# A change to a kernel

A Trainium2 kernel in Tile. Each change is traced through the code before it is run; then its result is given, and at the end why.

## The reference

~~~python
import jax, jax.numpy as jnp
from jax import lax
import numpy as np
D_MODEL = 1024
BATCH = 1
SEQ = 512
DEPTH = 1
N_ATTN_HEADS = 8
HEAD_DIM = 64
ATTN_WIDTH = N_ATTN_HEADS * HEAD_DIM
POOL_WIDTH = D_MODEL - ATTN_WIDTH
POOL_WINDOWS = (2, 4, 8, 16)
N_POOL_GROUPS = len(POOL_WINDOWS)
POOL_GROUP = POOL_WIDTH // N_POOL_GROUPS
IN_WIDTH = 3 * ATTN_WIDTH + POOL_WIDTH
MOBA_BLOCK = 256
MOBA_TOPK = 3
QUERY_CHUNK = 32
D_FF = 4 * D_MODEL
EPS = 1e-6
kernel_name = "hymba_moba_pool_sqrelu_block"
def _alibi_slopes(n_heads):
    return jnp.asarray(2.0 ** (-8.0 * np.arange(1, n_heads + 1) / n_heads), dtype=jnp.float32)
def rms_norm(x, g):
    xf = x.astype(jnp.float32)
    y = xf * lax.rsqrt(jnp.mean(xf * xf, axis=-1, keepdims=True) + EPS)
    return (y * g.astype(jnp.float32)).astype(x.dtype)
def moba_attention(q, k, v):
    B, H, S, Dh = q.shape
    nb = -(-S // MOBA_BLOCK)
    pad = nb * MOBA_BLOCK - S
    kp = jnp.pad(k, ((0, 0), (0, 0), (0, pad), (0, 0)))
    vp = jnp.pad(v, ((0, 0), (0, 0), (0, pad), (0, 0)))
    kb = kp.reshape(B, H, nb, MOBA_BLOCK, Dh)
    vb = vp.reshape(B, H, nb, MOBA_BLOCK, Dh)
    slopes = _alibi_slopes(H)
    scale = HEAD_DIM ** -0.5
    counts = jnp.asarray(np.clip(S - np.arange(nb) * MOBA_BLOCK, 1, MOBA_BLOCK), dtype=jnp.float32)
    kmean = kb.astype(jnp.float32).sum(axis=3) / counts[:, None]
    pos = jnp.arange(S)
    qblk = pos // MOBA_BLOCK
    gate = jnp.einsum('bhtd,bhnd->bhtn', q.astype(jnp.float32), kmean)
    past = jnp.arange(nb)[None, :] < qblk[:, None]
    gate = jnp.where(past[None, None], gate, -jnp.inf)
    n_sel = max(1, min(MOBA_TOPK, nb - 1))
    _, sel = lax.top_k(gate, n_sel)
    sel_valid = jnp.arange(n_sel)[None, :] < qblk[:, None]
    nc = S // QUERY_CHUNK
    qc = q.reshape(B, H, nc, QUERY_CHUNK, Dh).transpose(2, 0, 1, 3, 4)
    selc = sel.reshape(B, H, nc, QUERY_CHUNK, n_sel).transpose(2, 0, 1, 3, 4)
    validc = sel_valid.reshape(nc, QUERY_CHUNK, n_sel)
    bi = jnp.arange(B)[:, None, None, None]
    hi = jnp.arange(H)[None, :, None, None]
    blk_off = jnp.arange(MOBA_BLOCK)
    def chunk(args):
        c, q_c, sel_c, valid_c = args
        t = c * QUERY_CHUNK + jnp.arange(QUERY_CHUNK)
        own = t[0] // MOBA_BLOCK
        k_own = lax.dynamic_index_in_dim(kb, own, axis=2, keepdims=False)
        v_own = lax.dynamic_index_in_dim(vb, own, axis=2, keepdims=False)
        s_own = own * MOBA_BLOCK + blk_off
        sc_own = jnp.einsum('bhtd,bhsd->bhts', q_c, k_own).astype(jnp.float32) * scale
        dist_own = (t[:, None] - s_own[None, :]).astype(jnp.float32)
        sc_own = sc_own - slopes[:, None, None] * dist_own[None]
        sc_own = jnp.where((s_own[None, :] <= t[:, None])[None, None], sc_own, -jnp.inf)
        k_sel = kb[bi, hi, sel_c]
        v_sel = vb[bi, hi, sel_c]
        s_sel = sel_c[..., None] * MOBA_BLOCK + blk_off
        sc_sel = jnp.einsum('bhtd,bhtrsd->bhtrs', q_c, k_sel).astype(jnp.float32) * scale
        dist_sel = (t[None, None, :, None, None] - s_sel).astype(jnp.float32)
        sc_sel = sc_sel - slopes[None, :, None, None, None] * dist_sel
        sc_sel = jnp.where(valid_c[None, None, :, :, None], sc_sel, -jnp.inf)
        scores = jnp.concatenate(
            [sc_own, sc_sel.reshape(B, H, QUERY_CHUNK, n_sel * MOBA_BLOCK)], axis=-1)
        p = jax.nn.softmax(scores, axis=-1)
        p_own = p[..., :MOBA_BLOCK].astype(v.dtype)
        p_sel = p[..., MOBA_BLOCK:].reshape(B, H, QUERY_CHUNK, n_sel, MOBA_BLOCK).astype(v.dtype)
        out = (jnp.einsum('bhts,bhsd->bhtd', p_own, v_own)
               + jnp.einsum('bhtrs,bhtrsd->bhtd', p_sel, v_sel))
        return out.astype(q.dtype)
    out = lax.map(chunk, (jnp.arange(nc), qc, selc, validc))
    return out.transpose(1, 2, 0, 3, 4).reshape(B, H, S, Dh)
def multiscale_pool(u, w_pool, pool_scale):
    B, S, _ = u.shape
    ug = u.astype(jnp.float32).reshape(B, S, N_POOL_GROUPS, POOL_GROUP)
    cs = jnp.cumsum(ug, axis=1)
    pos = jnp.arange(S)
    outs = []
    for g, w in enumerate(POOL_WINDOWS):
        c = cs[:, :, g]
        prev = jnp.pad(c, ((0, 0), (w, 0), (0, 0)))[:, :S]
        cnt = jnp.minimum(pos + 1, w).astype(jnp.float32)[None, :, None]
        outs.append((c - prev) / cnt - ug[:, :, g])
    mixed = jnp.stack(outs, axis=2)
    y = jnp.einsum('bsgc,gcd->bsgd', mixed, w_pool.astype(jnp.float32))
    y = y.reshape(B, S, POOL_WIDTH) * pool_scale.astype(jnp.float32)
    return y.astype(u.dtype)
def setup_inputs(seed: int = 0) -> dict:
    key = jax.random.key(seed)
    ks = jax.random.split(key, 12)
    f32 = jnp.float32
    x = jax.random.normal(ks[0], (BATCH, SEQ, D_MODEL), f32)
    norm_mix = 1.0 + 0.02 * jax.random.normal(ks[1], (DEPTH, D_MODEL), f32)
    w_in = jax.random.normal(ks[2], (DEPTH, D_MODEL, IN_WIDTH), f32) * D_MODEL ** -0.5
    w_pool = jax.random.normal(ks[3], (DEPTH, N_POOL_GROUPS, POOL_GROUP, POOL_GROUP), f32) * POOL_GROUP ** -0.5
    pool_scale = 1.0 + 0.02 * jax.random.normal(ks[4], (DEPTH, POOL_WIDTH), f32)
    w_out = jax.random.normal(ks[5], (DEPTH, D_MODEL, D_MODEL), f32) * D_MODEL ** -0.5
    norm_mlp = 1.0 + 0.02 * jax.random.normal(ks[6], (DEPTH, D_MODEL), f32)
    w_up = jax.random.normal(ks[7], (DEPTH, D_MODEL, D_FF), f32) * D_MODEL ** -0.5
    w_down = jax.random.normal(ks[8], (DEPTH, D_FF, D_MODEL), f32) * D_FF ** -0.5
    norm_final = 1.0 + 0.02 * jax.random.normal(ks[9], (D_MODEL,), f32)
    return {"x": x, "norm_mix": norm_mix, "w_in": w_in, "w_pool": w_pool,
            "pool_scale": pool_scale, "w_out": w_out, "norm_mlp": norm_mlp,
            "w_up": w_up, "w_down": w_down, "norm_final": norm_final}
def reference(x, norm_mix, w_in, w_pool, pool_scale, w_out, norm_mlp, w_up, w_down, norm_final):
    B, S, _ = x.shape
    for l in range(DEPTH):
        h = rms_norm(x, norm_mix[l])
        proj = h @ w_in[l]
        q, k, v, u = jnp.split(proj, [ATTN_WIDTH, 2 * ATTN_WIDTH, 3 * ATTN_WIDTH], axis=-1)
        to_heads = lambda t: t.reshape(B, S, N_ATTN_HEADS, HEAD_DIM).transpose(0, 2, 1, 3)
        a = moba_attention(to_heads(q), to_heads(k), to_heads(v))
        a = a.transpose(0, 2, 1, 3).reshape(B, S, ATTN_WIDTH)
        p = multiscale_pool(u, w_pool[l], pool_scale[l])
        x = x + jnp.concatenate([a, p], axis=-1) @ w_out[l]
        h = rms_norm(x, norm_mlp[l])
        x = x + jnp.square(jax.nn.relu(h @ w_up[l])) @ w_down[l]
    return rms_norm(x, norm_final)
_drawn_inputs = setup_inputs
def setup_inputs(seed=0):
    import zlib
    import numpy as np
    out = dict(_drawn_inputs(seed))
    spreads = {}
    factors = {'norm_mix': 4.136, 'pool_scale': 13.818, 'norm_mlp': 10.974, 'norm_final': 8.157}
    for name, (base, spread) in spreads.items():
        noise = np.random.default_rng([zlib.crc32(name.encode()), seed]).standard_normal(out[name].shape)
        drawn = base * np.exp(spread * noise) if base else spread * noise
        out[name] = __import__('jax').numpy.asarray(drawn.astype(out[name].dtype))
    for name, factor in factors.items():
        out[name] = (out[name] * factor).astype(out[name].dtype)
    return out
~~~

## The kernel

This version passes the check below.

~~~python
from contextlib import ExitStack
import concourse.bass as bass
import concourse.tile as tile
from concourse import mybir
from concourse.masks import make_identity
from concourse._compat import with_exitstack
F32 = mybir.dt.float32
F32R = mybir.dt.float32r
AF = mybir.ActivationFunctionType
ALU = mybir.AluOpType
PSUM = bass.MemoryType.PSUM
P = 128
D = 1024
T = 512
NT = T // P
KD = D // P
DFF = 4096
NF = DFF // P
NH = 8
HD = 64
AW = NH * HD
NPAIR = NH // 2
WINDOWS = (2, 4, 8, 16)
PAD = 16
EPS = 1e-6
BIG = 3.0e38
LAST = 4
LAST_AT = (8, 10, 11, 13)
HALVED = 3
WARM = 11
RAW = 3
PAIRS = 14
def in_program_order(tc):
    last = {}
    for i in tc.nc.cur_bb.bb.instructions:
        if i.engine in last:
            tc.add_manual_dep(i, last[i.engine].name,
                              mybir.DependencyInfo(mybir.DependencyClass.NoSync, mybir.DependencyReason.DATA),
                              reason="program order")
        last[i.engine] = i
@with_exitstack
def hybrid_block(
    ctx: ExitStack,
    tc: tile.TileContext,
    x: bass.AP,
    norm_mix: bass.AP,
    w_in: bass.AP,
    w_pool: bass.AP,
    pool_scale: bass.AP,
    w_out: bass.AP,
    norm_mlp: bass.AP,
    w_up: bass.AP,
    w_down: bass.AP,
    norm_final: bass.AP,
    out: bass.AP,
):
    nc = tc.nc
    def as32(t):
        return t.bitcast(F32)
    def tok(t):
        return slice(t * P, (t + 1) * P)
    HALF = (slice(0, 512), slice(512, 1024))
    const = ctx.enter_context(tc.tile_pool(name="const", bufs=1))
    small = ctx.enter_context(tc.tile_pool(name="small", bufs=2))
    wp = ctx.enter_context(tc.tile_pool(name="wp", bufs=4))
    xp = ctx.enter_context(tc.tile_pool(name="xp", bufs=1))
    hp = ctx.enter_context(tc.tile_pool(name="hp", bufs=2))
    ps = ctx.enter_context(tc.tile_pool(name="ps", bufs=8, space=PSUM))
    def bank():
        return ps.tile([P, 512], F32, tag="bank", name="bank")
    w_in_v = w_in[0].rearrange("(kd p) f -> p kd f", p=P)
    w_up_v = w_up[0].rearrange("(kd p) f -> p kd f", p=P)
    def cols_of(view, c):
        return view[:, :, c:c + P], [KD, P]
    def rows_of(w, c):
        return w[0, c * P:(c + 1) * P, :], [D]
    PCH = (7, 6, 5, 4)
    chunks = [cols_of(w_in_v, 0), cols_of(w_in_v, AW), cols_of(w_in_v, 3 * AW + 3 * P)]
    for i in range(1, NPAIR):
        chunks += [cols_of(w_in_v, c) for c in (i * P, 3 * AW + (3 - i) * P, AW + i * P)]
    chunks += [rows_of(w_out, c) for c in PCH + (0, 1, 2, 3)]
    chunks += [cols_of(w_up_v, f * P) for f in range(NF)]
    scr = ctx.enter_context(tc.tile_pool(name="scr", bufs=1, space=bass.MemoryType.DRAM))
    t2_t1l = [scr.tile([P, D], F32, tag=f"ta{p}", name=f"ta{p}") for p in range(PAIRS)]
    t3_t1h = [scr.tile([P, D], F32, tag=f"tb{p}", name=f"tb{p}") for p in range(PAIRS)]
    steps = [(0, p, k) for p in range(PAIRS) for k in range(2)]
    for p in range(PAIRS):
        steps.append((1, p, 1))
        if p in LAST_AT:
            steps.append((2, LAST_AT.index(p), 0))
    LEFT, RIGHT = HALF
    def rows(f, cols=slice(None)):
        return w_down[0, f * P:(f + 1) * P, cols]
    for sweep, p, k in steps:
        if sweep == 2:
            parts = [(slice(None), rows(2 * PAIRS + p))]
        elif sweep == 0:
            parts = [(LEFT, rows(2 * p + k, LEFT)), (RIGHT, (t2_t1l, t3_t1h)[k][p][:, LEFT])]
        else:
            parts = [(slice(None), rows(2 * p + 1))]
        chunks.append((parts, [D]))
    raws, more = [], []
    def load():
        if chunks:
            src, shape = chunks.pop(0)
            if more and len(more) % (RAW + 1) == 0:
                raw = more[0].tile([P] + shape, F32, tag="raw", name="raw")
            else:
                raw = wp.tile([P] + shape, F32, tag="raw", name="raw", bufs=RAW)
            if more:
                more.append(None)
            for cols, part in src if isinstance(src, list) else [(slice(None), src)]:
                nc.sync.dma_start(raw[:, cols], part)
            raws.append((raw, shape))
    def split_into(hi, lo, src, sub=None):
        nc.scalar.copy(hi, src)
        (sub or nc.vector).tensor_sub(lo, src, as32(hi))
    def next_split(hi=None, lo=None, sub=None):
        raw, shape = raws.pop(0)
        if hi is None:
            hi = wp.tile([P] + shape, F32R, tag="whi", name="whi")
            lo = wp.tile([P] + shape, F32R, tag="wlo", name="wlo")
        split_into(hi, lo, raw, sub)
        load()
        return hi, lo
    ready = []
    def prefetch(n, sub=None):
        for _ in range(n):
            ready.append(next_split(sub=sub))
    x_t = [xp.tile([P, D], F32, tag=f"x{t}", name=f"x{t}") for t in range(NT)]
    for cols in HALF:
        nc.sync.dma_start(x_t[0][:, cols], x[0, tok(0), cols])
    def bcast_row(src):
        t = const.tile([P, D], F32, tag="grow", name="grow")
        nc.sync.dma_start(t, bass.AP(tensor=src.tensor, offset=src.offset, ap=[[0, P], [1, D]]))
        return t
    g_row = const.tile([1, D], F32, tag="grow", name="g_row")
    nc.scalar.dma_start(g_row, norm_mix)
    ident = const.tile([P, P], F32, name="ident")
    make_identity(nc, ident)
    mhalf = const.tile([P, 1], F32, name="mhalf")
    nc.vector.memset(mhalf, -0.5)
    ones = const.tile([1, P], F32, name="ones")
    nc.vector.memset(ones, 1.0)
    nc.scalar.activation(small.tile([P, 1], F32, tag="ms", name="warm"), mhalf, AF.Square)
    warm = bank()
    for _ in range(WARM):
        nc.tensor.transpose(warm[:, :P], ident, ident)
    g_mix = [bank() for _ in HALF]
    for k, cols in enumerate(HALF):
        nc.tensor.matmul(g_mix[k], lhsT=ones, rhs=g_row[:, cols], start=True, stop=True)
    def mm3(acc, a, b, first, last):
        nc.tensor.matmul(acc, lhsT=a[0], rhs=b[0], start=first, stop=False)
        nc.tensor.matmul(acc, lhsT=a[0], rhs=b[1], start=False, stop=False)
        nc.tensor.matmul(acc, lhsT=a[1], rhs=b[0], start=False, stop=last)
    def squares(src, dump, ss, k):
        nc.scalar.activation(dump, src, AF.Square, scale=1.0 / 32, accum_out=ss[:, k:k + 1])
    def mean_of(ss):
        ms = small.tile([P, 1], F32, tag="ms", name="ms")
        nc.vector.scalar_tensor_tensor(ms, ss[:, 0:1], EPS, ss[:, 1:2], op0=ALU.add, op1=ALU.add)
        return ms
    def rsqrt(ms):
        rstd = small.tile([P, 1], F32, tag="rstd", name="rstd")
        nc.gpsimd.tensor_tensor(rstd, ms, mhalf, op=ALU.pow)
        return rstd
    def turn_half(src):
        tp = bank()
        for j in range(4):
            nc.tensor.transpose(tp[:, tok(j)], src[:, tok(j)], ident)
        return tp
    def blocks(tp):
        return tp.rearrange("p (j c) -> p j c", c=P)
    mix = ExitStack()
    cp = mix.enter_context(tc.tile_pool(name="cp", bufs=1, reuse_waits="tile"))
    cat_h = [cp.tile([P, T], F32R, tag=f"ch{c}", name=f"ch{c}") for c in range(KD)]
    cat_l = [cp.tile([P, T], F32R, tag=f"cl{c}", name=f"cl{c}") for c in range(KD)]
    v_s = cp.tile([P, NT, NPAIR, 4, HD], F32R, name="v_s")
    def v_split(t, acc):
        split_into(v_s[:, t, :, 0:4:3, :], v_s[:, t, :, 1:3, :], acc.rearrange("p (i j d) -> p i j d", j=2, d=HD))
    h_h = [hp.tile([P, KD // 2, T], F32R, tag="hh", name="hh") for _ in range(2)]
    h_l = [hp.tile([P, KD // 2, T], F32R, tag="hl", name="hl") for _ in range(2)]
    def hT(kd, sl=slice(None)):
        return h_h[kd // 4][:, kd % 4, sl], h_l[kd // 4][:, kd % 4, sl]
    with tc.tile_pool(name="s1", bufs=1, reuse_waits="tile") as s1:
        wv_raw = []
        def wv_load():
            j = len(wv_raw)
            wv_raw.append(s1.tile([P, 2, AW], F32, tag=f"wvr{j}", name=f"wvr{j}"))
            nc.sync.dma_start(wv_raw[j], w_in_v[:, 2 * j:2 * j + 2, 2 * AW:3 * AW])
        wv_load()
        wv_load()
        nc.sync.dma_start(x_t[1], x[0, tok(1), :])
        wv_load()
        wv_load()
        for t in (2, 3):
            nc.sync.dma_start(x_t[t], x[0, tok(t), :])
        for _ in range(RAW):
            load()
        wv_h = [s1.tile([P, AW], F32R, tag=f"wvh{kd}", name=f"wvh{kd}") for kd in range(KD)]
        wv_l = [s1.tile([P, AW], F32R, tag=f"wvl{kd}", name=f"wvl{kd}") for kd in range(KD)]
        def wv_hi(copy, *kds):
            for kd in kds:
                copy(wv_h[kd], wv_raw[kd // 2][:, kd % 2, :])
        def wv_lo(eng, *kds):
            for kd in kds:
                eng.tensor_sub(wv_l[kd], wv_raw[kd // 2][:, kd % 2, :], as32(wv_h[kd]))
        def stats(t):
            xn = s1.tile([P, D], F32, tag="xn", name="xn", bufs=2)
            ss = small.tile([P, 3], F32, tag="ss", name="ss")
            for k, cols in enumerate(HALF):
                squares(x_t[t][:, cols], xn[:, cols], ss, k)
            return xn, rsqrt(mean_of(ss))
        def normed(t, xn, rstd, halves=(0, 1)):
            for k in halves:
                nc.vector.scalar_tensor_tensor(xn[:, HALF[k]], x_t[t][:, HALF[k]], rstd, g_mix[k], op0=ALU.mult,
                                               op1=ALU.mult)
        def turned_hi(t, tps, halves=(0, 1)):
            for k in halves:
                nc.scalar.copy(h_h[k][:, :, tok(t)], blocks(tps[k]))
        def turned_lo(t, tps, halves=(0, 1)):
            for k in halves:
                nc.vector.tensor_sub(h_l[k][:, :, tok(t)], blocks(tps[k]), as32(h_h[k][:, :, tok(t)]))
        def values(t, acc, kds, order=("hh", "lh", "hl")):
            for n, pq in enumerate(order):
                for kd in kds:
                    a = hT(kd, tok(t))["hl".index(pq[0])]
                    w = (wv_h, wv_l)["hl".index(pq[1])][kd]
                    nc.tensor.matmul(acc, lhsT=a, rhs=w, start=n == 0 and kd == 0, stop=n == 2 and kd == KD - 1)
        xn, rstd = stats(0)
        normed(0, xn, rstd, (0,))
        wv_hi(nc.vector.tensor_copy, 0, 1)
        normed(0, xn, rstd, (1,))
        tps = [turn_half(xn[:, cols]) for cols in HALF]
        wv_hi(nc.scalar.copy, 2)
        turned_hi(0, tps)
        wv_lo(nc.vector, 0)
        wv_lo(nc.gpsimd, 1)
        turned_lo(0, tps)
        accs = [bank() for _ in range(2)]
        values(0, accs[0], (0, 1), ("hh", "hl", "lh"))
        wv_hi(nc.scalar.copy, 3)
        wv_lo(nc.vector, 2)
        wv_lo(nc.gpsimd, 3)
        values(0, accs[0], (2, 3))
        xn, rstd = stats(1)
        wv_hi(nc.scalar.copy, 4, 5)
        wv_lo(nc.gpsimd, 4)
        normed(1, xn, rstd, (0,))
        wv_lo(nc.vector, 5)
        normed(1, xn, rstd, (1,))
        values(0, accs[0], (4, 5))
        wv_hi(nc.scalar.copy, 6, 7)
        wv_lo(nc.vector, 6)
        wv_lo(nc.gpsimd, 7)
        tps = [turn_half(xn[:, cols]) for cols in HALF]
        turned_hi(1, tps)
        turned_lo(1, tps)
        values(0, accs[0], (6, 7))
        for t in range(1, NT):
            if t + 1 < NT:
                xn, rstd = stats(t + 1)
                normed(t + 1, xn, rstd)
                accs.append(bank())
            v_split(t - 1, accs[t - 1])
            for kds in ((0, 1), (2, 3), (4, 5)):
                values(t, accs[t], kds)
            if t + 1 < NT:
                tps = [turn_half(xn[:, cols]) for cols in HALF]
                turned_hi(t + 1, tps)
                turned_lo(t + 1, tps)
            values(t, accs[t], (6, 7))
            prefetch(1)
        v_split(t, accs[t])
    attn = ExitStack()
    pp = attn.enter_context(tc.tile_pool(name="pp", bufs=2, reuse_waits="tile"))
    early = ExitStack()
    at = early.enter_context(tc.tile_pool(name="at", bufs=2, reuse_waits="tile"))
    dist = at.tile([P, T], F32, tag="dist", name="dist", bufs=1)
    nc.gpsimd.iota(dist, pattern=[[-1, T]], base=T - P, channel_multiplier=1,
                   allow_small_or_imprecise_dtypes=True)
    nc.gpsimd.affine_select(dist, dist, pattern=[[-1, T]], compare_op=ALU.is_ge, fill=BIG,
                            base=T - P, channel_multiplier=1)
    psc = const.tile([P, 4], F32, name="psc")
    nc.sync.dma_start(psc, pool_scale[0].rearrange("(g p) -> p g", p=P))
    rc = const.tile([P, 4, PAD], F32, name="rc")
    nc.gpsimd.iota(rc, pattern=[[0, 4], [1, PAD]], base=1, channel_multiplier=0,
                   allow_small_or_imprecise_dtypes=True)
    for g, w in enumerate(WINDOWS):
        nc.vector.tensor_scalar_min(rc[:, g, :], rc[:, g, :], float(w))
    nc.vector.reciprocal(rc, rc)
    def tables(i):
        tabs = []
        for j in range(2):
            tabs.append(at.tile([P, T], F32, tag="tab", name="tab"))
            nc.gpsimd.tensor_scalar_mul(tabs[j], dist, 2.0 ** (-8.0 * (2 * i + j + 1) / NH))
        return tabs
    def project():
        w = ready.pop(0)
        acc = bank()
        for kd in range(KD):
            mm3(acc, (w[0][:, kd, :], w[1][:, kd, :]), hT(kd), kd == 0, kd == KD - 1)
        return acc
    PART = ((slice(0, 64), slice(64, 128)), (slice(64, 128), slice(0, 64)))
    def queries(acc):
        heads = []
        for m, o in PART:
            qs = at.tile([P, T], F32R, tag="qs", name="qs")
            nc.scalar.activation(qs[m], acc[m], AF.Copy, scale=-0.125)
            nc.vector.scalar_tensor_tensor(qs[o], acc[m], -0.125, as32(qs[m]), op0=ALU.mult, op1=ALU.subtract)
            heads.append([qs])
        return heads
    def keys(heads, acc):
        for j, (m, o) in enumerate(PART):
            heads[j] += [at.tile([P, T], F32R, tag=k, name=k) for k in ("ka", "kb")]
            nc.scalar.copy(heads[j][1][m], acc[m])
        for j, (m, o) in enumerate(PART):
            ka, kb = heads[j][1:]
            nc.vector.tensor_sub(ka[o], acc[m], as32(ka[m]))
            nc.scalar.copy(kb[o], as32(ka[m]))
        for j, (m, o) in enumerate(PART):
            ka, kb = heads[j][1:]
            nc.vector.tensor_copy(kb[m], as32(ka[o]))
    GROUPS = ((0, 2), (1,), (3,))
    def softmax(heads, tabs):
        probs, sums = [[], []], []
        def scale(n):
            p, w, sm = sums[n]
            rs = small.tile([P, 1], F32, tag="rs", name="rs", bufs=4)
            nc.vector.reciprocal(rs, sm)
            nc.vector.tensor_scalar_mul(p[:, :w], p[:, :w], rs)
        for j in range(2):
            qs, ka, kb = heads[j]
            by_qi = {}
            for group in GROUPS:
                sc, at_col = bank(), 0
                for qi in group:
                    w = (qi + 1) * P
                    by_qi[qi] = sc[:, at_col:at_col + w]
                    at_col += w
                    for n, k in enumerate((ka, kb)):
                        nc.tensor.matmul(by_qi[qi], lhsT=qs[:, tok(qi)], rhs=k[:, :w], start=n == 0, stop=n == 1)
                for qi in group:
                    w = (qi + 1) * P
                    p = pp.tile([P, T], F32, tag="p", name="p", bufs=8)
                    mn = small.tile([P, 1], F32, tag="mn", name="mn", bufs=4)
                    sm = small.tile([P, 1], F32, tag="sm", name="sm", bufs=4)
                    nc.vector.tensor_tensor_reduce(out=p[:, :w], in0=by_qi[qi], in1=tabs[j][:, T - w:], scale=1.0,
                                                   scalar=BIG, op0=ALU.add, op1=ALU.min, accum_out=mn)
                    nc.scalar.activation(p[:, :w], p[:, :w], AF.Exp, scale=-1.0, bias=mn, accum_out=sm)
                    probs[j].append((qi, p))
                    sums.append((p, w, sm))
                    if len(sums) > 2:
                        scale(len(sums) - 3)
        scale(2 * NT - 2)
        scale(2 * NT - 1)
        return probs
    def turn(probs):
        pt_h = pp.tile([P, 13, P], F32R, tag="pth", name="pth")
        pt_l = pp.tile([P, 13, P], F32R, tag="ptl", name="ptl")
        probs = dict(probs)
        for group in GROUPS:
            tp, at_col, parts = bank(), 0, []
            for qi in group:
                w = (qi + 1) * P
                part = tp[:, at_col:at_col + w]
                at_col += w
                for kc in range(qi + 1):
                    nc.tensor.transpose(part[:, tok(kc)], probs[qi][:, tok(kc)], ident)
                bl = slice(qi, 4 * qi + 1, 3)
                parts.append((pt_h[:, bl, :], pt_l[:, bl, :], blocks(part)))
            for hi, lo, src in parts:
                nc.scalar.copy(hi, src)
            for hi, lo, src in parts:
                nc.vector.tensor_sub(lo, src, as32(hi))
        return pt_h, pt_l
    def attend(h, pt):
        i, j = divmod(h, 2)
        acc = bank()
        for kc in range(NT):
            bl = slice(4 * kc, 3 * kc + NT)
            v = v_s[:, kc, i, 2 * j:2 * j + 2, :].rearrange("p s d -> p (s d)")
            for n in range(2):
                nc.tensor.matmul(acc[:, kc * P:], lhsT=v, rhs=pt[n][:, bl, :], start=kc == 0 and n == 0,
                                 stop=kc == NT - 1 and n == 1)
        m, o = PART[j]
        fix = pp.tile([P, T], F32, tag="p", name="fix", bufs=8)
        nc.scalar.copy(cat_h[i][m], acc[m])
        nc.scalar.copy(fix[m], acc[o])
        nc.vector.tensor_sub(cat_l[i][m], acc[m], as32(cat_h[i][m]))
        def add_fix(eng):
            eng.tensor_tensor(cat_l[i][m], as32(cat_l[i][m]), fix[m], op=ALU.add)
        return add_fix
    def pool_sum(g, acc):
        n = PAD + T
        u = at.tile([P, n], F32, tag="u", name="u", bufs=1)
        nc.gpsimd.memset(u[:, :PAD], 0.0)
        nc.scalar.copy(u[:, PAD:], acc)
        wpl = at.tile([P, P], F32, tag="wpl", name="wpl", bufs=1)
        nc.sync.dma_start(wpl, w_pool[0, g])
        s, lo, step = u, 0, 1
        while step < WINDOWS[g]:
            nxt = at.tile([P, n], F32, tag="us", name="us")
            lo += step
            nc.gpsimd.tensor_tensor(nxt[:, lo:], s[:, lo:], s[:, lo - step:n - step], op=ALU.add)
            s, step = nxt, 2 * step
        return u, s, wpl
    def pool_mix(g, u, s, wpl):
        mx = at.tile([P, PAD + T], F32, tag="us", name="mx")
        nc.vector.scalar_tensor_tensor(mx[:, PAD:], s[:, PAD:], 1.0 / WINDOWS[g], u[:, PAD:], op0=ALU.mult,
                                       op1=ALU.subtract)
        nc.vector.tensor_mul(mx[:, :PAD], s[:, PAD:2 * PAD], rc[:, g, :])
        nc.vector.tensor_sub(mx[:, PAD:2 * PAD], mx[:, :PAD], u[:, PAD:2 * PAD])
        m_s = [at.tile([P, T], F32R, tag=f"mx{k}", name=f"mx{k}") for k in "hl"]
        w_s = [at.tile([P, P], F32R, tag=f"wpl{k}", name=f"wpl{k}") for k in "hl"]
        split_into(*m_s, mx[:, PAD:])
        split_into(*w_s, wpl)
        return w_s, m_s
    def pool_out(g, w_s, m_s):
        y = bank()
        mm3(y, w_s, m_s, True, True)
        c = 4 + g
        nc.scalar.activation(cat_h[c], y, AF.Copy, scale=psc[:, g:g + 1])
        nc.vector.scalar_tensor_tensor(cat_l[c], y, psc[:, g:g + 1], as32(cat_h[c]), op0=ALU.mult,
                                       op1=ALU.subtract)
    def out_tile(t, cs, ws, last_late, done=None):
        accs = [bank() for _ in HALF]
        def products(half, ns):
            for n in ns:
                c, w = cs[n], ws[n]
                mm3(accs[half], (cat_h[c][:, tok(t)], cat_l[c][:, tok(t)]),
                    (w[0][:, HALF[half]], w[1][:, HALF[half]]), n == 0, n == len(cs) - 1)
        if last_late:
            for half in range(2):
                products(half, range(3))
        for half in range(2):
            products(half, range(3 if last_late else 0, 4))
            nc.vector.tensor_add(x_t[t][:, HALF[half]], accs[half], x_t[t][:, HALF[half]])
            if done is not None:
                done(half)
    tabs = tables(0)
    heads = queries(project())
    prefetch(1)
    acc = project()
    keys(heads, acc)
    prefetch(1)
    acc = project()
    sums = pool_sum(3, acc)
    probs = softmax(heads, tabs)
    prefetch(1)
    for i in range(NPAIR - 1):
        g = 3 - i
        mean = pool_mix(g, *sums)
        acc = project()
        heads = queries(acc)
        prefetch(1)
        acc = project()
        sums = pool_sum(g - 1, acc)
        tabs = tables(i + 1)
        pt = [turn(p) for p in probs]
        prefetch(1, nc.vector if i < NPAIR - 2 else nc.gpsimd)
        acc = project()
        if i < NPAIR - 2:
            prefetch(1)
        else:
            prefetch(1, nc.gpsimd)
            before, mean = mean, pool_mix(0, *sums)
        keys(heads, acc)
        fixes = [attend(2 * i + j, pt[j]) for j in range(2)]
        pool_out(g, *(mean if i < NPAIR - 2 else before))
        if i == NPAIR - 2:
            pool_out(0, *mean)
            prefetch(1, nc.gpsimd)
        for fix in fixes:
            fix(nc.gpsimd)
        probs = softmax(heads, tabs)
    wo = [ready.pop(0) for _ in range(4)]
    g_mlp = bcast_row(norm_mlp)
    early.close()
    wa_pool = attn.enter_context(tc.tile_pool(name="wa", bufs=1, reuse_waits="tile"))
    wa = []
    def wa_split():
        c = len(wa)
        wa.append(next_split(wa_pool.tile([P, D], F32R, tag=f"wah{c}", name=f"wah{c}"),
                             wa_pool.tile([P, D], F32R, tag=f"wal{c}", name=f"wal{c}")))
    for t in range(NT):
        if t == NT // 2:
            pt = [turn(p) for p in probs]
        out_tile(t, PCH, wo, t == 0)
        wa_split()
    for j in range(2):
        attend(2 * (NPAIR - 1) + j, pt[j])(nc.vector)
    prefetch(2)
    h2_h = [hp.tile([P, KD // 2, T], F32R, tag="hh", name="hh") for _ in range(2)]
    h2_l = [hp.tile([P, KD // 2, T], F32R, tag="hl", name="hl") for _ in range(2)]
    def normed2(t, rstd):
        out = []
        for cols in HALF:
            xg = pp.tile([P, T], F32, tag="p", name="xg", bufs=8)
            nc.vector.scalar_tensor_tensor(xg, x_t[t][:, cols], rstd, g_mlp[:, cols], op0=ALU.mult, op1=ALU.mult)
            out.append(xg)
        return out
    def turn2(t, xg):
        for half in range(2):
            tp = turn_half(xg[half])
            split_into(h2_h[half][:, :, tok(t)], h2_l[half][:, :, tok(t)], blocks(tp))
    def h2T(kd, sl=slice(None)):
        return h2_h[kd // 4][:, kd % 4, sl], h2_l[kd // 4][:, kd % 4, sl]
    def up(acc, w, sl=slice(None)):
        for kd in range(KD):
            mm3(acc, (w[0][:, kd, :], w[1][:, kd, :]), h2T(kd, sl), kd == 0, kd == KD - 1)
    before = None
    for t in range(NT):
        ss = small.tile([P, 3], F32, tag="ss", name="ss")
        def done(half):
            squares(x_t[t][:, HALF[half]], pp.tile([P, T], F32, tag="p", name="sq", bufs=8), ss, half)
        out_tile(t, range(4), wa, t == 0, done)
        rstd = rsqrt(mean_of(ss))
        if before is not None:
            turn2(t - 1, before)
        before = normed2(t, rstd)
        if t == 0:
            prefetch(HALVED - 2)
    w_first = [ready.pop(0) for _ in range(HALVED)]
    first = []
    for n, w in enumerate(w_first):
        if n == HALVED - 1:
            turn2(NT - 1, before)
        first.append([bank(), bank()])
        up(first[-1][0][:, :T // 2], w, slice(0, T // 2))
    prefetch(1)
    attn.close()
    mix.close()
    sp = ctx.enter_context(tc.tile_pool(name="sp", bufs=1, reuse_waits="tile"))
    more += [sp] + [None] * RAW
    load()
    HT = T // 2
    pairs = [ExitStack(), ctx]
    a_p = [None] * PAIRS
    for half in (1, 0):
        ap = pairs[half].enter_context(tc.tile_pool(name=f"ap{half}", bufs=1, reuse_waits="tile"))
        for p in range(half * PAIRS // 2, (half + 1) * PAIRS // 2):
            a_p[p] = ap.tile([P, 6, HT], F32, tag=f"a{p}", name=f"a{p}")
    tsum = {}
    def t_load(p):
        r0, r1 = [sp.tile([P, D], F32R, tag=f"a{k}", name=f"r{k}", bufs=2) for k in "hl"]
        nc.sync.dma_start(as32(r0), rows(2 * p))
        nc.sync.dma_start(as32(r1[:, LEFT]), rows(2 * p + 1, RIGHT))
        tsum[p] = r0, r1
    def t_sums(p):
        r0, r1 = tsum[p]
        (b11, b12), b22 = [as32(r0[:, cols]) for cols in HALF], as32(r1[:, LEFT])
        nc.vector.tensor_add(b22, b22, b12)
        nc.vector.tensor_add(b12, b12, b11)
        nc.vector.tensor_add(b11, b11, b22)
        split_into(r1[:, RIGHT], r0[:, RIGHT], b12)
    def t_store(p):
        r0, r1 = tsum.pop(p)
        nc.sync.dma_start(t2_t1l[p], as32(r0))
        nc.sync.dma_start(t3_t1h[p], as32(r1))
    t1 = {}
    def t1_load(p):
        tile_ = hp.tile([P, 2, 2, T], F32R, tag=f"h{'hl'[p // 2 % 2]}", name="t1")
        for k in range(2):
            nc.sync.dma_start(as32(tile_[:, k, 0, :]), t3_t1h[p + k][:, RIGHT])
            nc.sync.dma_start(as32(tile_[:, k, 1, :]), t2_t1l[p + k][:, RIGHT])
            t1[p + k] = tile_[:, k, 0, :], tile_[:, k, 1, :]
    late = []
    def halves(v):
        return v.rearrange("p (s t) -> p s t", t=HT)
    def sqrelu(f, acc, ks=(0, 1)):
        n = len(ks)
        z = ap.tile([P, T], F32, tag="z", name="z")
        nc.scalar.activation(z[:, :n * HT], acc, AF.Relu)
        if f < 2 * PAIRS:
            at_slots = slice(3, 5) if f % 2 else slice(0, 3, 2)
            if n == 1:
                at_slot = (3 + ks[0]) if f % 2 else 2 * ks[0]
                at_slots = slice(at_slot, at_slot + 1)
            nc.vector.tensor_mul(a_p[f // 2][:, at_slots, :], halves(acc), halves(z[:, :n * HT]))
        else:
            nc.vector.tensor_mul(z, acc, z)
            late.append([sp.tile([P, T], F32R, tag=f"r{k}", name=f"r{k}", bufs=LAST) for k in "hl"])
            if f < NF - 1:
                split_into(*late[-1], z)
        return z
    def a_sums(p):
        a = a_p[p]
        nc.vector.tensor_sub(a[:, 5, :], a[:, 0, :], a[:, 2, :])
        nc.vector.tensor_sub(a[:, 2, :], a[:, 4, :], a[:, 2, :])
        nc.vector.tensor_add(a[:, 1, :], a[:, 0, :], a[:, 2, :])
    def s4(p):
        a = a_p[p]
        nc.vector.tensor_sub(a[:, 1, :], a[:, 3, :], a[:, 1, :])
    def a_split(p, sweep):
        a = a_p[p]
        n = 4 - sweep
        hi, lo = [sp.tile([P, 4, HT], F32R, tag=f"a{k}", name=f"a{k}", bufs=2) for k in "hl"]
        if sweep == 0:
            flat = a.rearrange("p s t -> p (s t)")
            src = bass.AP(tensor=flat.tensor, offset=flat.offset, ap=[flat.ap[0], [4 * HT, 2], [1, 2 * HT]])
            views = [v.rearrange("p (i j) t -> p i (j t)", j=2) for v in (hi, lo)]
        else:
            src = a[:, 1:4, :]
            views = [v[:, :n, :] for v in (hi, lo)]
        split_into(*views, src)
        return hi, lo
    def t4():
        r0, r1 = raws[0][0], raws[1][0]
        nc.vector.tensor_add(r1[:, LEFT], r1[:, LEFT], r0[:, RIGHT])
    w_last = []
    def advance():
        sweep, p, k = steps.pop(0)
        raw, shape = raws.pop(0)
        if sweep == 2:
            hi, lo = [mp.tile([P, D], F32R, tag=f"wl{k}{p}", name=f"wl{k}{p}") for k in "hl"]
            w_last.append((hi, lo))
        else:
            hi = wp.tile([P] + shape, F32R, tag="whi", name="whi")
            lo = wp.tile([P] + shape, F32R, tag="wlo", name="wlo")
            ready.append((hi, lo))
        split_into(hi, lo, raw)
        load()
    t_load(0)
    a_s = []
    for f in range(NF):
        p, odd = divmod(f, 2)
        if odd and p + 1 < PAIRS:
            t_load(p + 1)
        if f < HALVED:
            up(first[f][1][:, :T // 2], w_first[f], slice(T // 2, T))
            for k in range(2):
                sqrelu(f, first[f][k][:, :T // 2], (k,))
        else:
            acc = bank()
            up(acc, ready.pop(0))
            z = sqrelu(f, acc)
        if f < NF - 4:
            prefetch(1)
        else:
            if not odd:
                t4()
            advance()
        if f == 4:
            g_fin = bcast_row(norm_final)
        if odd and p < PAIRS:
            a_sums(p)
            t_sums(p)
        elif not odd and 0 < p <= PAIRS:
            t_store(p - 1)
        if f in (NF - 3, NF - 2):
            a_s.append(a_split(len(a_s), 0))
    banks = [[bank() for _ in range(2)] for _ in range(4)]
    m1, m6, m7, m4 = banks
    def half_of(k):
        return slice(k * P, (k + 1) * P)
    def product(accs, a, s, w, cols, first, last):
        for j in range(2):
            mm3(accs[j], (a[0][:, s, half_of(j)], a[1][:, s, half_of(j)]), (w[0][:, cols], w[1][:, cols]), first, last)
    def x_at(i, j, cols):
        return x_t[2 * i + j][:, HALF[cols]]
    y = [a_p[PAIRS // 2 + k][:, 4:6, :].rearrange("p s t -> p (s t)") for k in range(6)]
    for p in range(PAIRS):
        a, first, last = a_s.pop(0), p == 0, p == PAIRS - 1
        if last:
            s4(0)
            a_s.append(a_split(0, 1))
            s4(1)
        else:
            if steps[0][0] == 0:
                t4()
            if not first:
                a_s.append(a_split(p + 1, 0))
        w = ready.pop(0)
        product(m1, a, 0, w, LEFT, first, last)
        product(m6, a, 1, w, RIGHT, first, last)
        if last:
            for j in range(2):
                nc.scalar.copy(y[j], m1[j])
        advance()
        if last:
            for j in range(2):
                nc.vector.tensor_sub(y[2 + j], m6[j], y[j])
        w = ready.pop(0)
        product(m7, a, 3, w, RIGHT, first, last)
        product(m4, a, 2, w, LEFT, first, False)
        advance()
        if p == 1:
            split_into(*late[-1], z)
        if p % 2 and p < 8:
            t1_load(p - 1)
    for j in range(2):
        nc.vector.tensor_sub(y[4 + j], y[2 + j], m7[j])
    def add_y():
        for j in range(2):
            yield nc.vector.tensor_add(x_at(0, j, 0), x_at(0, j, 0), y[j])
            yield nc.vector.tensor_add(x_at(0, j, 1), x_at(0, j, 1), y[2 + j])
            yield nc.vector.tensor_sub(x_at(1, j, 0), x_at(1, j, 0), y[4 + j])
            yield nc.vector.tensor_add(x_at(1, j, 1), x_at(1, j, 1), y[4 + j])
    m2, m5, m3 = m1, m6, m7
    adds = add_y()
    for p in range(PAIRS):
        a, first, last = a_s.pop(0), p == 0, p == PAIRS - 1
        if p + 2 < PAIRS:
            s4(p + 2)
        for _ in range(2 if 0 < p < 4 else 1):
            if not first:
                next(adds, None)
        if not last:
            a_s.append(a_split(p + 1, 1))
        if p == PAIRS // 2 - 2:
            pairs[0].close()
            mp = ctx.enter_context(tc.tile_pool(name="mp", bufs=1, reuse_waits="tile"))
        w = ready.pop(0)
        product(m2, a, 2, w, LEFT, first, False)
        product(m5, a, 1, t1.pop(p), slice(None), first, last)
        product(m3, a, 0, w, RIGHT, first, False)
        while steps and (steps[0][0] == 2 or steps[0][1] <= p + 3):
            advance()
        if p % 2 and p + 7 < PAIRS:
            t1_load(p + 7)
    for i in range(2):
        for j in range(2):
            nc.vector.tensor_sub(x_at(i, j, 1), x_at(i, j, 1), m5[j])
    accs = [[m1[0], m3[0]], [m1[1], m3[1]], [m4[0], m5[0]], [m4[1], None]]
    def down(acc, r_s, w, t, cols, first, last):
        mm3(acc, (r_s[0][:, tok(t)], r_s[1][:, tok(t)]), (w[0][:, cols], w[1][:, cols]), first, last)
    def residual(acc, t, cols):
        nc.vector.tensor_add(x_t[t][:, cols], acc, x_t[t][:, cols])
    ops = list(zip(late, w_last))
    for t in range(NT):
        parts = [(cols, accs[t][k], (t, k) == (2, 1)) for k, cols in enumerate(HALF)]
        if t == NT - 1:
            parts[1:] = [(slice(512, 832), bank()[:, :320], True), (slice(832, 1024), bank()[:, :192], True)]
        ss = small.tile([P, 3], F32, tag="ss", name="ss")
        o = mp.tile([P, D], F32, tag="o", name="o", bufs=2)
        for k, (cols, acc, fresh) in enumerate(parts):
            for n, op in enumerate(ops):
                down(acc, *op, t, cols, fresh and n == 0, n == LAST - 1)
            residual(acc, t, cols)
            sq = mp.tile([P, T], F32, tag="sq", name="sq", bufs=1)
            squares(x_t[t][:, cols], sq[:, :cols.stop - cols.start], ss, k)
            eng = nc.gpsimd if t == NT - 1 and k < 2 else nc.vector
            eng.tensor_tensor(o[:, cols], x_t[t][:, cols], g_fin[:, cols], op=ALU.mult)
            if k == 1 and len(parts) == 3:
                nc.gpsimd.tensor_tensor(ss[:, 0:1], ss[:, 0:1], ss[:, 1:2], op=ALU.add)
        if len(parts) == 3:
            ms = mean_of(ss[:, 0:3:2])
        else:
            ms = mean_of(ss)
        rstd = rsqrt(ms)
        nc.scalar.activation(o[:, HALF[0]], o[:, HALF[0]], AF.Copy, scale=rstd)
        nc.vector.tensor_scalar_mul(o[:, HALF[1]], o[:, HALF[1]], rstd)
        for k, q in ((1, nc.sync), (0, nc.scalar)):
            q.dma_start(out[0, tok(t), HALF[k]], o[:, HALF[k]])
    in_program_order(tc)
_INS = ["x", "norm_mix", "w_in", "w_pool", "pool_scale", "w_out", "norm_mlp", "w_up", "w_down", "norm_final"]
_OUTS = [((1, T, D), "float32")]
def kernel(**inputs):
    import numpy as _np
    import concourse.bacc as _bacc
    import concourse.tile as _tile
    from concourse import mybir as _mybir
    from concourse.bass_utils import run_bass_kernel_spmd as _run
    nc = _bacc.Bacc("TRN2", target_bir_lowering=False, num_devices=1, dynamic_dma_scratch_size=1024)
    arrays, args = {}, []
    for name in _INS:
        a = _np.ascontiguousarray(inputs[name])
        arrays[f"in_{name}_dram"] = a
        args.append(nc.dram_tensor(f"in_{name}_dram", a.shape, _mybir.dt.from_np(a.dtype), kind="ExternalInput").ap())
    for i, (shape, dtype) in enumerate(_OUTS):
        dt = _mybir.dt.from_np(_np.dtype(dtype))
        args.append(nc.dram_tensor(f"out_{i}_dram", shape, dt, kind="ExternalOutput").ap())
    with _tile.TileContext(nc) as tc:
        hybrid_block(tc, *args)
    r = _run(nc, [arrays], core_ids=[0])
    got = tuple(r.results[0][f"out_{i}_dram"] for i in range(len(_OUTS)))
    return got[0]
~~~

## The check

Each version is built for the chip and then run in the instruction-level simulator with its race detector on. The run must end, and the outputs must be finite and agree with the reference within bounds. A version can fail by a data race, a semaphore race, a deadlock, NaN or inf, wrong values, a read of memory that it has not written, or a refusal by the build. The simulator fills memory that was never written with NaN and refuses most reads of bytes that still belong to an earlier tile. Tile gives a tile its slot at its first write; tiles of one tag take their slots in the order in which the code first writes them, while other ready work may be reordered; a deadlock over slots is found when the kernel is built. The race detector takes semaphore waits and drains, with what follows from them, as order. Queue order serves between TensorE's matmuls and transposes, except in the row-tile case below; on another engine it does not order a compute instruction's write after an earlier compute instruction's read, whatever the distance. It also counts as data races, when nothing orders them, two engines on one PSUM bank and 32-partition quadrant, reads included; two matmuls from different row tiles of one tiling mode into one bank and quadrant; and two Pool instructions in which different Q7 cores both read or both write the same 16 partitions, the cores being counted from each operand's start partition. A wait on an engine's compute instruction covers its earlier compute instructions. Most reads of SBUF or PSUM bytes last written under another tensor's name are refused, padding included.

## Change 1, to the kernel above

~~~diff
--- before.py
+++ after.py
@@ -24,12 +24,11 @@
 PAD = 16
 EPS = 1e-6
 BIG = 3.0e38
-LAST = 4
-LAST_AT = (8, 10, 11, 13)
 HALVED = 3
 WARM = 11
 RAW = 3
-PAIRS = 14
+PAIRS = NF // 2
+ENDING = 4
 def in_program_order(tc):
     last = {}
     for i in tc.nc.cur_bb.bb.instructions:
@@ -84,17 +83,12 @@
     t2_t1l = [scr.tile([P, D], F32, tag=f"ta{p}", name=f"ta{p}") for p in range(PAIRS)]
     t3_t1h = [scr.tile([P, D], F32, tag=f"tb{p}", name=f"tb{p}") for p in range(PAIRS)]
     steps = [(0, p, k) for p in range(PAIRS) for k in range(2)]
-    for p in range(PAIRS):
-        steps.append((1, p, 1))
-        if p in LAST_AT:
-            steps.append((2, LAST_AT.index(p), 0))
+    steps += [(1, p, 1) for p in range(PAIRS)]
     LEFT, RIGHT = HALF
     def rows(f, cols=slice(None)):
         return w_down[0, f * P:(f + 1) * P, cols]
     for sweep, p, k in steps:
-        if sweep == 2:
-            parts = [(slice(None), rows(2 * PAIRS + p))]
-        elif sweep == 0:
+        if sweep == 0:
             parts = [(LEFT, rows(2 * p + k, LEFT)), (RIGHT, (t2_t1l, t3_t1h)[k][p][:, LEFT])]
         else:
             parts = [(slice(None), rows(2 * p + 1))]
@@ -564,25 +558,17 @@
             nc.sync.dma_start(as32(tile_[:, k, 0, :]), t3_t1h[p + k][:, RIGHT])
             nc.sync.dma_start(as32(tile_[:, k, 1, :]), t2_t1l[p + k][:, RIGHT])
             t1[p + k] = tile_[:, k, 0, :], tile_[:, k, 1, :]
-    late = []
     def halves(v):
         return v.rearrange("p (s t) -> p s t", t=HT)
     def sqrelu(f, acc, ks=(0, 1)):
         n = len(ks)
         z = ap.tile([P, T], F32, tag="z", name="z")
         nc.scalar.activation(z[:, :n * HT], acc, AF.Relu)
-        if f < 2 * PAIRS:
-            at_slots = slice(3, 5) if f % 2 else slice(0, 3, 2)
-            if n == 1:
-                at_slot = (3 + ks[0]) if f % 2 else 2 * ks[0]
-                at_slots = slice(at_slot, at_slot + 1)
-            nc.vector.tensor_mul(a_p[f // 2][:, at_slots, :], halves(acc), halves(z[:, :n * HT]))
-        else:
-            nc.vector.tensor_mul(z, acc, z)
-            late.append([sp.tile([P, T], F32R, tag=f"r{k}", name=f"r{k}", bufs=LAST) for k in "hl"])
-            if f < NF - 1:
-                split_into(*late[-1], z)
-        return z
+        at_slots = slice(3, 5) if f % 2 else slice(0, 3, 2)
+        if n == 1:
+            at_slot = (3 + ks[0]) if f % 2 else 2 * ks[0]
+            at_slots = slice(at_slot, at_slot + 1)
+        nc.vector.tensor_mul(a_p[f // 2][:, at_slots, :], halves(acc), halves(z[:, :n * HT]))
     def a_sums(p):
         a = a_p[p]
         nc.vector.tensor_sub(a[:, 5, :], a[:, 0, :], a[:, 2, :])
@@ -594,7 +580,10 @@
     def a_split(p, sweep):
         a = a_p[p]
         n = 4 - sweep
-        hi, lo = [sp.tile([P, 4, HT], F32R, tag=f"a{k}", name=f"a{k}", bufs=2) for k in "hl"]
+        if sweep and p >= PAIRS - ENDING:
+            hi, lo = [mp.tile([P, 3, HT], F32R, tag=f"e{k}", name=f"e{k}", bufs=ENDING) for k in "hl"]
+        else:
+            hi, lo = [sp.tile([P, 4, HT], F32R, tag=f"a{k}", name=f"a{k}", bufs=2) for k in "hl"]
         if sweep == 0:
             flat = a.rearrange("p s t -> p (s t)")
             src = bass.AP(tensor=flat.tensor, offset=flat.offset, ap=[flat.ap[0], [4 * HT, 2], [1, 2 * HT]])
@@ -607,25 +596,23 @@
     def t4():
         r0, r1 = raws[0][0], raws[1][0]
         nc.vector.tensor_add(r1[:, LEFT], r1[:, LEFT], r0[:, RIGHT])
-    w_last = []
     def advance():
-        sweep, p, k = steps.pop(0)
+        steps.pop(0)
         raw, shape = raws.pop(0)
-        if sweep == 2:
-            hi, lo = [mp.tile([P, D], F32R, tag=f"wl{k}{p}", name=f"wl{k}{p}") for k in "hl"]
-            w_last.append((hi, lo))
-        else:
-            hi = wp.tile([P] + shape, F32R, tag="whi", name="whi")
-            lo = wp.tile([P] + shape, F32R, tag="wlo", name="wlo")
-            ready.append((hi, lo))
+        hi = wp.tile([P] + shape, F32R, tag="whi", name="whi")
+        lo = wp.tile([P] + shape, F32R, tag="wlo", name="wlo")
+        ready.append((hi, lo))
         split_into(hi, lo, raw)
         load()
+    sums_at = {1 + p * (NF - 4) // (PAIRS - 1): p for p in range(PAIRS)}
     t_load(0)
     a_s = []
     for f in range(NF):
         p, odd = divmod(f, 2)
-        if odd and p + 1 < PAIRS:
-            t_load(p + 1)
+        if f in sums_at and sums_at[f] + 1 < PAIRS:
+            t_load(sums_at[f] + 1)
+        if f == NF - 1:
+            a_s.append(a_split(1, 0))
         if f < HALVED:
             up(first[f][1][:, :T // 2], w_first[f], slice(T // 2, T))
             for k in range(2):
@@ -633,7 +620,7 @@
         else:
             acc = bank()
             up(acc, ready.pop(0))
-            z = sqrelu(f, acc)
+            sqrelu(f, acc)
         if f < NF - 4:
             prefetch(1)
         else:
@@ -642,13 +629,14 @@
             advance()
         if f == 4:
             g_fin = bcast_row(norm_final)
-        if odd and p < PAIRS:
+        if odd and p < PAIRS - 1:
             a_sums(p)
-            t_sums(p)
-        elif not odd and 0 < p <= PAIRS:
-            t_store(p - 1)
-        if f in (NF - 3, NF - 2):
-            a_s.append(a_split(len(a_s), 0))
+        if f in sums_at:
+            t_sums(sums_at[f])
+        elif f - 1 in sums_at:
+            t_store(sums_at[f - 1])
+        if f == NF - 2:
+            a_s.append(a_split(0, 0))
     banks = [[bank() for _ in range(2)] for _ in range(4)]
     m1, m6, m7, m4 = banks
     def half_of(k):
@@ -682,10 +670,10 @@
                 nc.vector.tensor_sub(y[2 + j], m6[j], y[j])
         w = ready.pop(0)
         product(m7, a, 3, w, RIGHT, first, last)
-        product(m4, a, 2, w, LEFT, first, False)
+        product(m4, a, 2, w, LEFT, first, last)
         advance()
         if p == 1:
-            split_into(*late[-1], z)
+            a_sums(PAIRS - 1)
         if p % 2 and p < 8:
             t1_load(p - 1)
     for j in range(2):
@@ -694,10 +682,14 @@
         for j in range(2):
             yield nc.vector.tensor_add(x_at(0, j, 0), x_at(0, j, 0), y[j])
             yield nc.vector.tensor_add(x_at(0, j, 1), x_at(0, j, 1), y[2 + j])
+            yield nc.vector.tensor_add(x_at(1, j, 0), m4[j], x_at(1, j, 0))
             yield nc.vector.tensor_sub(x_at(1, j, 0), x_at(1, j, 0), y[4 + j])
             yield nc.vector.tensor_add(x_at(1, j, 1), x_at(1, j, 1), y[4 + j])
+    def one(acc, a, s, j, w, cols, first, last):
+        mm3(acc, (a[0][:, s, half_of(j)], a[1][:, s, half_of(j)]), (w[0][:, cols], w[1][:, cols]), first, last)
     m2, m5, m3 = m1, m6, m7
     adds = add_y()
+    ending = []
     for p in range(PAIRS):
         a, first, last = a_s.pop(0), p == 0, p == PAIRS - 1
         if p + 2 < PAIRS:
@@ -705,41 +697,48 @@
         for _ in range(2 if 0 < p < 4 else 1):
             if not first:
                 next(adds, None)
-        if not last:
+        if p == PAIRS // 2 - 2:
             a_s.append(a_split(p + 1, 1))
-        if p == PAIRS // 2 - 2:
             pairs[0].close()
             mp = ctx.enter_context(tc.tile_pool(name="mp", bufs=1, reuse_waits="tile"))
+        elif not last:
+            a_s.append(a_split(p + 1, 1))
         w = ready.pop(0)
-        product(m2, a, 2, w, LEFT, first, False)
-        product(m5, a, 1, t1.pop(p), slice(None), first, last)
-        product(m3, a, 0, w, RIGHT, first, False)
-        while steps and (steps[0][0] == 2 or steps[0][1] <= p + 3):
+        if p < PAIRS - ENDING:
+            product(m2, a, 2, w, LEFT, first, False)
+            product(m5, a, 1, t1.pop(p), slice(None), first, last)
+            for j in range(2):
+                one(m3[j], a, 0, j, w, RIGHT, first, j == 1 and p == PAIRS - ENDING - 1)
+        else:
+            product(m5, a, 1, t1.pop(p), slice(None), first, last)
+            ending.append((a, w))
+        while steps and steps[0][1] <= p + 3:
             advance()
         if p % 2 and p + 7 < PAIRS:
             t1_load(p + 7)
-    for i in range(2):
+    for i in (1, 0):
         for j in range(2):
             nc.vector.tensor_sub(x_at(i, j, 1), x_at(i, j, 1), m5[j])
-    accs = [[m1[0], m3[0]], [m1[1], m3[1]], [m4[0], m5[0]], [m4[1], None]]
-    def down(acc, r_s, w, t, cols, first, last):
-        mm3(acc, (r_s[0][:, tok(t)], r_s[1][:, tok(t)]), (w[0][:, cols], w[1][:, cols]), first, last)
+    nc.vector.tensor_add(x_at(0, 1, 1), m3[1], x_at(0, 1, 1))
     def residual(acc, t, cols):
         nc.vector.tensor_add(x_t[t][:, cols], acc, x_t[t][:, cols])
-    ops = list(zip(late, w_last))
-    for t in range(NT):
-        parts = [(cols, accs[t][k], (t, k) == (2, 1)) for k, cols in enumerate(HALF)]
-        if t == NT - 1:
-            parts[1:] = [(slice(512, 832), bank()[:, :320], True), (slice(832, 1024), bank()[:, :192], True)]
+    for t in (2, 3, 0, 1):
+        end = t == 1
+        parts = [(cols, None, False) for cols in HALF]
+        if t < 2:
+            parts = [(LEFT, m2[t], False), (RIGHT, m3[t], False)]
+        if end:
+            parts[1:] = [(slice(512, 832), m4[0][:, :320], True), (slice(832, 1024), m4[1][:, :192], True)]
         ss = small.tile([P, 3], F32, tag="ss", name="ss")
         o = mp.tile([P, D], F32, tag="o", name="o", bufs=2)
         for k, (cols, acc, fresh) in enumerate(parts):
-            for n, op in enumerate(ops):
-                down(acc, *op, t, cols, fresh and n == 0, n == LAST - 1)
-            residual(acc, t, cols)
+            if acc is not None:
+                for n, (a, w) in enumerate(ending):
+                    one(acc, a, 0 if k else 2, t, w, cols, fresh and n == 0, n == ENDING - 1)
+                residual(acc, t, cols)
             sq = mp.tile([P, T], F32, tag="sq", name="sq", bufs=1)
             squares(x_t[t][:, cols], sq[:, :cols.stop - cols.start], ss, k)
-            eng = nc.gpsimd if t == NT - 1 and k < 2 else nc.vector
+            eng = nc.gpsimd if end and k < 2 else nc.vector
             eng.tensor_tensor(o[:, cols], x_t[t][:, cols], g_fin[:, cols], op=ALU.mult)
             if k == 1 and len(parts) == 3:
                 nc.gpsimd.tensor_tensor(ss[:, 0:1], ss[:, 0:1], ss[:, 1:2], op=ALU.add)
~~~

### Trace

1. The hunks, in the diff's order.
- Constants: `LAST` and `LAST_AT` go, `PAIRS` is 16, `ENDING = 4`.
- `steps` and chunks: 32 sweep-0 entries and 16 sweep-1 entries; `ta{p}`/`tb{p}` DRAM tiles for p 0 to 15.
- `sqrelu`: always writes `a_p[f // 2]`; the `late` tiles go.
- `a_split`: for sweep 1 and p ≥ 12 it uses tags `eh`/`el` in `mp`.
- `advance`: the sweep-2 branch goes.
- `sums_at` is new and schedules `t_load`, `t_sums` and `t_store`; `a_split(0, 0)` moves to f = 30 and `a_split(1, 0)` to f = 31; `a_sums(15)` moves to the product loop at p = 1.
- m4 is closed in the first sweep and added in `add_y`; the last four pairs of m2 and m3 are deferred to `ending`.
- Final loop: token order 2, 3, 0, 1, with m4's banks reused for t = 1.

2. SBUF space. Each `a_p` tile is 6*256*4 = 6144 bytes, so two more add 12288. Removing the `r` tags (2 tags, 4 buffers, 2048 bytes) frees 16384, so the sum at that point falls by 4096. Later, closing `ap0` releases 8*6144 + 2048 = 51200 bytes. `mp` takes 2*4*3072 + 2*4096 + 2048 = 34816 bytes, which fits in that gap.

3. Does `a_split(p, 1)` name `mp` before it exists? `mp` is made at p = 6, and the first use is `a_split(12, 1)` at p = 11. The name is bound in time. At p = 6, `a_split(7, 1)` reads `a_p[7]` before `pairs[0].close()`, and `s4(8)` touches the other pool. Nothing later reads `a_p[0..7]`.

4. Are the activation sums ready? `a_sums` runs for p 0 to 14 at odd f, and `a_sums(15)` runs in the first product loop at p = 1. `a_split(15, 0)` runs at p = 14, after it. `y` uses `a_p[8..13]`, slots 4:6, written at p = 15, after all their sweep-0 splits. Sweep 1 reads slots 1 to 3 only, so `y` survives.

5. The weight sums schedule, worked out from `1 + p * (NF - 4) // (PAIRS - 1)`, that is 1 + 28p//15:
- p = 0: 1; p = 1: 28//15 = 1, so 2; p = 2: 56//15 = 3, so 4; p = 3: 84//15 = 5, so 6.
- p = 4: 8; p = 5: 10; p = 6: 168//15 = 11, so 12; p = 7: 196//15 = 13, so 14.
- p = 8: 224//15 = 14, so 15; p = 9: 17; p = 10: 19; p = 11: 21; p = 12: 23; p = 13: 25; p = 14: 27; p = 15: 29.

The keys are distinct, so every pair gets `t_sums`. Keys 1, 2 and keys 14, 15 are adjacent.

6. Loads: `t_load(0)` comes before the loop. At f = 1 `t_load(1)` precedes `t_sums(0)`; at f = 2 `t_load(2)` precedes `t_sums(1)`. Every pair is in `tsum` before its sums. With two buffers of `ah`/`al`, pair 2 takes pair 0's slot after `t_sums(0)`, its last printed accessor if nothing stores pair 0. That makes no cycle.

7. Is every pair stored? The lines are `if f in sums_at: t_sums(sums_at[f])` and `elif f - 1 in sums_at: t_store(sums_at[f - 1])`.
- f = 1: in the map, `t_sums(0)`.
- f = 2: in the map, `t_sums(1)`. The `elif` is not reached, although f - 1 = 1 is pair 0's key.
- f = 3: not in the map, `t_store(1)`.
- f = 14: `t_sums(7)`. f = 15: in the map, `t_sums(8)`, and the `elif` is skipped again. f = 16: `t_store(8)`.
- f = 29: `t_sums(15)`; f = 30: `t_store(15)`.

So `t_store(0)` and `t_store(7)` are never called. No other call to `t_store` exists, and `tsum.pop` is only inside it, so entries 0 and 7 stay behind silently with no Python error.

8. Who else writes `ta0`, `tb0`, `ta7` or `tb7`? The only DMAs with `t2_t1l[p]` or `t3_t1h[p]` as destination are the two in `t_store`. Readers exist: the sweep-0 chunks carry `(RIGHT, (t2_t1l, t3_t1h)[k][p][:, LEFT])`, and `load()` issues `nc.sync.dma_start(raw[:, cols], part)` for p = 0, k = 0. `t1_load(0)` also reads the RIGHT halves of `ta0` and `tb0`, and `t1_load(6)` those of pair 7. These scratch tiles are therefore read with no write at all, on every schedule. In the old code even f from 2 to 28 stored p - 1 each time, so all 14 were written.

9. Could the omitted data be harmless? The left half of `ta0` feeds `whi`/`wlo`, then m6 through `w[..RIGHT]`; `t4` and m7 use `tb0`. These products reach the output. NaN would spread, but the first event is the unwritten read itself.

10. The `ah`/`al` rotation at the end: `t_load(15)` is at f = 27, its sums at 29 and its store at 30. `a_split(0, 0)` at f = 30 follows that store and takes pair 14's slot; `a_split(1, 0)` at f = 31 takes pair 15's. No slot cycle appears.

11. PSUM in the ending: m4's banks are read by `add_y` before t = 1 uses them. The generator yields 10 adds: p = 1, 2 and 3 take two each, then p = 4 to 7 take one each, so both m4 reads are issued well before p = 15. The first matmul of each reused bank has `fresh`, hence `start=True`. The Trainium skill's PSUM page says `first_mm` clears the bank's written bits and overwrites, so no old sum is added. m2 and m3 continue with `start=False` in banks whose bits their own groups set. m3[0] and m2 stay open until the final four operands.

12. m5 subtraction and token order: tiles 2 and 3 get m4, `y[4 + j]` and m5 before their output, with no accumulator left to add. Tiles 0 and 1 get m2 and m3 through `residual`. For t = 1 the right half takes m3[1] by the explicit add and the remaining four pairs through m4's banks, 320 + 192 = 512 columns. The algebra closes.

13. Forecast: the space, slots and PSUM reuse hold. The certain fault is the `elif` that drops the stores of pairs 0 and 7. The first fetch of `ta0` should be met as a read of scratch memory that nothing wrote, ahead of any NaN in an output.

Verdict before the run: it reads memory that it has not written, or goes out of bounds (chance of passing: 3 in 100).

### Result

The version produced NaN or inf.

~~~text
NonfiniteError: ta0_75 has 65536 nan elements, 100%
~~~

## Trying a fix

Steps 7 and 8 found it: `t_store(0)` never runs. The message's 65536 NaN elements of `ta0` are its 128 by 512 `LEFT` half, which `load()` fetches. Pair 7 needs the same cure, and each store must precede the `t_load` that reuses its slot.

~~~diff
--- before.py
+++ after.py
@@ -610,4 +610,6 @@
     for f in range(NF):
         p, odd = divmod(f, 2)
+        if f - 1 in sums_at:
+            t_store(sums_at[f - 1])
         if f in sums_at and sums_at[f] + 1 < PAIRS:
             t_load(sums_at[f] + 1)
@@ -634,6 +636,4 @@
         if f in sums_at:
             t_sums(sums_at[f])
-        elif f - 1 in sums_at:
-            t_store(sums_at[f - 1])
         if f == NF - 2:
             a_s.append(a_split(0, 0))
~~~

All sixteen pairs are now stored, pair 0 at f = 2 and pair 7 at f = 15, before the first scratch fetch at f = 24. Each store comes before `t_load(2)` or `t_load(9)` on the sync queue, so two `ah`/`al` buffers cause no cycle; a plain `if` in the old place would. No space is added. The remaining risk is a fault in the deferred products that the NaN hid, though the slots, slices and sums recount correctly. Chance of passing: 90 in 100.

The patched version passed the check.

The run confirms that storing all sixteen pairs clears the fault in the simulator; the patched version was not run on a chip. The patch cures the fault and keeps the new schedule. It gives up some distance between sums and stores, since each store now heads its trip. Both hunks ran together, so the cycle forecast for "a plain `if` in the old place" was not tested.

## Why change 1 failed

The rule is the one stated with the check: memory that was never written holds NaN, and a DRAM scratch tile is such memory until a DMA writes it. Before the change, sums ran only at odd f and stores at even f. The `elif` therefore never met two true conditions.

A chip would be harmed as well: by the code, two pairs' pre-added weights never reach DRAM, so their products would use whatever bytes lie there (not run).

The trace in hindsight. The cause was right, but the forecast kind was not: a read of unwritten memory was expected "ahead of any NaN in an output", and the check reported that read as NaN in the scratch tile itself. Step 7 decided the cause, with step 5's keys and step 8's search for other writers; all three recount correctly.

Step 9 is false in "`t4` and m7 use `tb0`". `t4` adds `r0[:, RIGHT]`, which holds `ta0`'s left half, to `r1[:, LEFT]`, which holds `w_down`; of the two only m7 reads `tb0`, and `ta0` thus also reaches m4. Step 4 is loose in "written at p = 15": that holds for `y[0]` to `y[3]`, while `y[4]` and `y[5]` are written just after that loop, which changes nothing in its conclusion. The patched version's pass settles the doubts on space, slots and PSUM reuse for the simulator.

To carry over. When a regular produce-then-store schedule is replaced by a computed map of trips, list the keys and look for adjacent ones: an `elif` on the previous key skips its store whenever the current trip is also a key.
